# A change to a kernel

A Trainium2 kernel in raw Bass. Each change is traced through the code before it is run; then its result is given, and at the end why.

## The inputs

From the reference program:

~~~python
D_MODEL = 1024
BATCH = 1
SEQ = 256
DEPTH = 2
CHUNK = 64
EPS = 1e-6
CONV_CH = D_MODEL // 2
CONV_WIDTH = 31
GLA_HEADS = 4
GLA_DK = D_MODEL // 16
GLA_DV = D_MODEL // 8
GLA_GATE_RANK = 16
GLA_GATE_TAU = 16.0
FOX_HEADS = 16
FOX_HD = D_MODEL // FOX_HEADS
Q_BLOCK = 128
PEER_HEADS = 8
PEER_NKEYS = 128
PEER_N = PEER_NKEYS * PEER_NKEYS
PEER_QDIM = 256
PEER_TOPK = 16
PEER_TOKEN_BLOCK = 128
EVEN_IN = 2 * CONV_CH + 2 * GLA_HEADS * GLA_DK + 2 * GLA_HEADS * GLA_DV + GLA_GATE_RANK
ODD_IN = 3 * FOX_HEADS * FOX_HD + FOX_HEADS
DEPTH_2 = 1
N_Q_HEADS = 8
N_KV_HEADS = 2
HEAD_DIM = 64
Q_GROUP = N_Q_HEADS // N_KV_HEADS
ATT_WIDTH = N_Q_HEADS * HEAD_DIM
KV_WIDTH = N_KV_HEADS * HEAD_DIM
WINDOW = 128
ATT_BLOCK = 128
SGU_WIDTH = D_MODEL // 2
SGU_GROUPS = 8
SGU_GROUP_DIM = SGU_WIDTH // SGU_GROUPS
SGU_CHUNK = 128
N_BRANCHES = 2
IN_WIDTH = ATT_WIDTH + 2 * KV_WIDTH + 2 * SGU_WIDTH + N_BRANCHES * D_MODEL
D_FF = 256 * ((8 * D_MODEL // 3 + 255) // 256)
def setup_inputs(seed=0):
    out = dict(first_inputs(seed))
    for name, value in second_inputs(seed + 1).items():
        if name != "x":
            out[name + "_2"] = value
    return out
def setup_inputs(seed=0):
    import zlib
    import numpy as np
    out = dict(_drawn_inputs(seed))
    spreads = {}
    factors = {'ev_conv_ln_b': 4.533,
     'ev_gate_b': 2.918,
     'od_q_norm_g': 4.445,
     'od_k_norm_g': 4.658,
     'ffn_norm': 3.79,
     'q_norm_2': 8.0,
     'k_norm_2': 8.0,
     'sinks_2': 115.264,
     'sgu_norm_2': 5.371,
     'conv_b_2': 4.786,
     'b_s_2': 3.157,
     'ffn_norm_2': 2.836}
    for name, (base, spread) in spreads.items():
        noise = np.random.default_rng([zlib.crc32(name.encode()), seed]).standard_normal(out[name].shape)
        drawn = base * np.exp(spread * noise) if base else spread * noise
        out[name] = jnp.asarray(drawn.astype(out[name].dtype))
    for name, factor in factors.items():
        out[name] = (out[name] * factor).astype(out[name].dtype)
    return out
~~~

## The kernel

This version passes the check below. Parts that the changes do not touch are left out, as marked.

~~~python
from contextlib import ExitStack
import numpy as np
import concourse.bass as bass
from concourse import mybir
F32 = mybir.dt.float32
F32R = mybir.dt.float32r
BF16 = mybir.dt.bfloat16
F16 = mybir.dt.float16
I32 = mybir.dt.int32
U16 = mybir.dt.uint16
U32 = mybir.dt.uint32
ALU = mybir.AluOpType
ACT = mybir.ActivationFunctionType
AX = mybir.AxisListType
P = 128
T = 256
TB = T // P
D = 1024
KC = D // P
# ... lines 20 to 22 left out
RING = 3
BODY = 6
# ... lines 25 to 35 left out
FH, HD = 16, 64
PH, NK, TOPK = 8, 128, 16
NEG_BIG = -3.0e38
QH, KVH, GROUP = 8, 2, 4
SG, SGD = 8, 64
# ... lines 41 to 47 stand in the diff
    ctx = ExitStack()
    with ctx:
        def sb(name, shape, dt=F32):
# ... lines 51 to 53 left out
        bank = [ctx.enter_context(nc.psum_tensor(f"bank{i}", [P, 512], F32)) for i in range(8)]
# ... lines 55 to 61 left out
        one = sb("one", [P, 1])
# ... lines 63 to 67 left out
        qk_gain = sb("qk_gain", [P, 4])
# ... lines 69 to 102 left out
        def b3(ap, n):
            return ap.rearrange("p (a b) -> p a b", a=n)
        xv, sqv = b3(xT[:, :], KC), b3(sq, KC)
        x_both = b3(x_parts[:, :], KC)
        xh, xl = x_both[:, :, 0:T], x_both[:, :, T:2 * T]
# ... lines 108 to 138 left out
        o_qk, o_sq = carve(16 * T), carve(16 * T)
        o_n = o_sq
        o_v = carve(TB * D)
        o_z = [carve(T) for _ in range(6)]
        fx_tab = carve(FH * 3 * P)
# ... lines 144 to 146 left out
        fx_y = carve(TB * D)
# ... lines 148 to 153 left out
        s_qk, s_sq, s_n = carve(6 * T), carve(6 * T), carve(6 * T)
# ... lines 155 to 184 left out
        rows_dram = nc.dram_tensor("rows_dram", (FH, T), F32).ap()
        names = """gains_loaded ev_raw ev_squares ev_turned ev_tokens ev_blank ev_tables_loaded tables_loaded keys_loaded od_tables_loaded sb_tables_loaded stored
# ... lines 187 to 198 left out
            sb_sq sb_sum sb_log sb_root sb_qk_ready sgu_mean sgu_log gate_open sgu_root sgu_v_ready sgu_w_ready
# ... lines 200 to 202 left out
        x_quarter = [sem(f"x_quarter{i}") for i in range(4)]
        POOL, DVE, WHOLE = range(3)
        HALF = NK // 2
# ... lines 206 to 213 stand in the diff
                ("sb_in_c", "sb_in", 24, POOL), ("sb_ab", "sb_ab", 8, POOL), ("sb_out", "sb_out", 8, POOL),
                ("up", "up", 4, (POOL, DVE)), ("up_b", "up", 2 * FC - 4, DVE), ("down", "down", FC, DVE)]
        starts, maker = {}, []
        for name, _, count, who in RUNS:
            starts[name] = len(maker)
            maker += [who[j % 2] if isinstance(who, tuple) else who for j in range(count)]
# ... lines 220 to 228 left out
        def unit_bank(u):
            return bank[u % UNITS]
# ... lines 231 to 245 left out
        def _(sp):
            def load(src, k):
                dst = ring[:, k % RING, :]
                sp.dma_start(b3(dst, 2) if len(src.shape) == 3 else dst, src).then_inc(slot_loaded[k % RING], 16)
            def stream(name, array, count):
                k0, at = starts[name], 0
# ... lines 252 to 257 stand in the diff
                    return a[array][j]
                while (array, at) in loaded:
                    at += 1
                loaded.update((array, at + j) for j in range(count))
                done = 0
                while done < min(RING, count):
                    if k0 + done >= RING:
                        sp.wait_ge(*low_bits(k0 + done - RING))
                    load(piece(at + done), k0 + done)
                    if k0 + done == 0:
# ... lines 268 to 274 stand in the diff
                            sp.wait_ge(*low_bits(k0 + j, i))
                            load(a[array][bass.ds(i * BODY + (at + done + j), 1)].rearrange("o p n -> (o p) n"), k0 + done + j)
                    done += BODY * loops
                for j in range(done, count):
# ... lines 279 to 301 left out
        def _(pool):
# ... lines 303 to 324 left out
            def low(k, i=0, w=0):
                pool.wait_ge(g["w_hi_done"], i * BODY + highs_up_to(k))
                pool.tensor_tensor(w_lo[:, k % RING, :], ring[:, k % RING, :], w_hi[:, k % RING, :].bitcast(F32),
                                   ALU.subtract).then_inc(g["lo_pool"], 1)
# ... lines 329 to 338 left out
            def lows(name, first, end):
                k0 = starts[name] + first
                loops = (end - first) // BODY
                if loops > 1:
                    with pool.Fori(0, loops) as i:
                        for j in range(BODY):
                            if maker[k0 + j] == POOL:
                                low(k0 + j, i)
                else:
                    loops = 0
                for j in range(BODY * loops, end - first):
                    if maker[k0 + j] == POOL:
                        low(k0 + j)
            pool.memset(e_at, 0.0).then_inc(g["ev_blank"], 1)
            for layer in range(2):
                lows(f"wq{layer}", 0, 16)
                pool.wait_ge(g["x_lo_done"], (4, 16)[layer])
# ... lines 356 to 364 left out
                            quadruple(layer, groups * half + 3 + q, i)
                    for m in range(3 + 3 * loops, groups):
                        quadruple(layer, groups * half + m)
# ... lines 368 to 374 stand in the diff
                        step(pool.affine_select(out=tab[:, :, dst], in_=tab[:, :, src], compare_op=ALU.is_ge, fill=-1e30,
# ... lines 376 to 381 stand in the diff
                    lows("sb_in", 0, RING)
                    pool.wait_ge(g["x_ready"], 4 * 4)
# ... lines 384 to 406 left out
        def _(act):
# ... lines 408 to 410 left out
            def high(k, i=0):
# ... lines 412 to 415 left out
                if last >= 0:
                    act.wait_ge(g["pieces_used"], i * BODY + (last + 1))
                A(w_hi[:, k % RING, :], ring[:, k % RING, :], ACT.Copy).then_inc(g["w_hi_done"], 1)
            def highs(to):
                while nh[0] < min(to, total_pieces):
                    if maker[nh[0]] != WHOLE:
                        high(nh[0])
                    nh[0] += 1
            def split(src, ready):
                if n[0]:
                    act.wait_ge(g["pieces_used"], n[0])
                for j in range(4):
                    ready(j)
                    A(xh[:, 2 * j:2 * j + 2, :], b3(src[:, j * 512:(j + 1) * 512], 2), ACT.Copy).then_inc(g["x_hi_done"], 1)
            def raw_norm(k, each, units):
                def square(j):
                    act.wait_ge(g["x_ready"], 4 * (k - 1) + j + 1)
                    A(sq[:, j * 512:(j + 1) * 512], xT[:, j * 512:(j + 1) * 512], ACT.Square).then_inc(g["norm_squared"], 1)
                def raw(j):
# ... lines 435 to 441 left out
                act.wait_ge(g["pieces_used"], n[0])
# ... lines 443 to 454 left out
                A(bank[4][:, T:2 * T], rr, ACT.Copy).then_inc(g["root_spread"], 1)
# ... lines 456 to 458 left out
                for j in range(4):
# ... lines 460 to 462 left out
                    else:
                        act.wait_ge(g["pieces_used"], n[0])
                    A(xh[:, 2 * j:2 * j + 2, :], b3(h32[:, j * 512:(j + 1) * 512], 2), ACT.Copy).then_inc(g["x_hi_done"], 1)
                highs(n[0] + 2)
                if k != G_FFN2:
                    act.wait_ge(g["units_out"], u[0])
            def roots(pairs, count, log, done, value, sums_ready=None):
                for k, (dst, sums) in enumerate(pairs):
                    if sums_ready:
                        act.wait_ge(g[sums_ready], value + k + 1)
                    A(dst, sums, ACT.Ln, bias=eps[:, 0:1], scale=1.0 / count).then_inc(g[log], 1)
                if sums_ready:
                    highs(n[0] + 3)
                for k, (dst, _) in enumerate(pairs):
                    act.wait_ge(g[log], value + k + 1)
                    A(dst, dst, ACT.Exp, scale=-0.5).then_inc(g[done], 1)
            def unit(outs, func=ACT.Copy, pieces=2, scale=1.0, view=None):
                n[0] += pieces
                highs(n[0] + 2)
                act.wait_ge(g["pieces_used"], n[0])
                src = unit_bank(u[0])[:, 0:pieces * T]
                if view:
                    src = view(src)
                A(outs, src, func, scale=scale).then_inc(g["units_out"], 1)
                u[0] += 1
            def token_major(dst, width, j):
                return dst.rearrange("p (b n) -> p b n", b=TB)[:, :, j * T:(j + 1) * T]
            def unit_loop(units, dst_of, func=ACT.Copy):
                loops = units // UNITS
                highs(n[0] + 2)
                if func != ACT.Copy:
                    nc.scalar.preload_act_table(func)
                if loops:
                    with act.Fori(0, loops) as i:
                        for q in range(UNITS):
                            for j in range(2):
                                high(n[0] + 2 * q + 2 + j, i)
                            act.wait_ge(g["pieces_used"], i * BODY + (n[0] + 2 * q + 2))
                            A(dst_of(i, q), unit_bank(u[0] + q)[:, :], func).then_inc(g["units_out"], 1)
                n[0] += BODY * loops
                nh[0] += BODY * loops
                u[0] += UNITS * loops
                for q in range(units % UNITS):
                    unit(dst_of(loops, q), func)
# ... lines 507 to 596 left out
            def experts(layer):
                raw_norm(1 + 2 * layer, layer == 1, 8)
                for s in range(8):
                    act.wait_ge(g["key_scored"], 8 * layer + s + 1)
                    A(sco[:, s * 512:(s + 1) * 512], bank[4 + s % 4][:, :], ACT.Copy).then_inc(g["scores_out"], 1)
                def gelu(s, i=0):
                    act.wait_ge(g["summed"], i * BODY + (NK * layer + 2 * s + 2))
                    v = big[:, bass.ds(i * BODY * T + s * 512, 512)]
                    A(v, v, ACT.Gelu).then_inc(g["units_out"], 1)
                def second_half(p, i=0):
                    act.wait_ge(g["pieces_used"], i * BODY + (of_u[layer] + p + 1))
                    A(half_at(p), expert_bank(p)[:, T:2 * T],
                      ACT.Copy).then_inc(g["copied"], 1)
# ... lines 610 to 645 left out
                def v_chunk(k, i=0):
                    A(xh[:, (first_v + k) % RING, :], big[:, bass.ds(i * BODY * T + k * T, T)], ACT.Copy).then_inc(g["ax_hi"], 1)
# ... lines 648 to 671 left out
            def attention(p, filler):
                def exps(h):
                    S, PR, sm = p["s"][h % 2], p["p"][h % 2], p["small"][:, (h % 2) * 8:(h % 2) * 8 + 8]
                    act.wait_ge(g["at_masked"], p["base"] + h + 1)
                    A(PR[:, 0:P], S[:, 0:P], ACT.Exp, bias=sm[:, 0:1], accum_out=sm[:, 2:3])
                    A(PR[:, P:3 * P], S[:, P:3 * P], ACT.Exp, bias=sm[:, 1:2], accum_out=sm[:, 3:4])
                    last = A(sm[:, 4:6], sm[:, 0:2], ACT.Exp, bias=sinks[:, h:h + 1])
                    last.then_inc(g["at_exped"], 1)
                exps(0)
                for h in range(p["heads"]):
# ... lines 682 to 688 left out
                    A(p["pt"][h % 2], bank[6][:, 0:3 * P], ACT.Copy).then_inc(g["at_pt"], 1)
                    if h % 2:
                        act.wait_ge(g["at_mixed"], c + 1)
                        A(p["y"][:, h // 2, :], bank[7][:, 0:T], ACT.Copy).then_inc(g["at_y"], 1)
            def fox():
                def exps(h):
                    S, PR, top = fx_s[h % 4], fx_p[h % 4], fx_max[:, (h % 4) * 2:(h % 4) * 2 + 2]
                    act.wait_ge(g["fox_masked"], h + 1)
                    A(PR[:, 0:P], S[:, 0:P], ACT.Exp, bias=top[:, 0:1], scale=-1.0, accum_out=fox_sum(fx_sum, h, 0))
                    A(PR[:, P:3 * P], S[:, P:3 * P], ACT.Exp, bias=top[:, 1:2], scale=-1.0,
                      accum_out=fox_sum(fx_sum, h, 1)).then_inc(g["fox_exped"], 1)
                def turned_out(h):
                    act.wait_ge(g["fox_turned"], h + 1)
                    A(fx_pt[h % 4], bank[h % 4][:, 0:3 * P], ACT.Copy).then_inc(g["fox_pt_act"], 1)
                def high_half(half):
                    for j in range(2):
# ... lines 705 to 744 stand in the diff
            raw_norm(G_MIX2, False, 3)
            unit(s_v, pieces=1)
            act.wait_ge(g["units_out"], u[0])
            for s in range(3):
                A(s_sq[:, s * 512:(s + 1) * 512], s_qk[:, s * 512:(s + 1) * 512], ACT.Square).then_inc(g["sb_sq"], 1)
# ... lines 750 to 768 left out
            act.wait_ge(g["units_out"], u[0])
# ... lines 770 to 779 left out
            def half_out(m, j, i=0):
                act.wait_ge(g["pieces_used"], i * BODY + (n[0] + 2 * m + j + 1))
                if m >= 5:
                    act.wait_ge(g["ff_in"], i * BODY + (2 * (m - 5) + j + 1))
                A(f_half[(2 * m + j) % BODY], bank[f_bank[m % 3][j]][:, T:2 * T], ACT.Copy).then_inc(g["ff_half"], 1)
            def last_tap(m, i=0):
                if m < 2:
                    act.wait_ge(g["units_out"], u[0] + m + 1)
# ... lines 788 to 819 left out
            def down_chunk(k, i=0):
                A(xh[:, (first_down + k) % RING, :], f_act[:, bass.ds(i * BODY * T + k * T, T)], ACT.Copy).then_inc(g["ax_hi"], 1)
# ... lines 822 to 848 left out
        def _(dve):
# ... lines 850 to 857 left out
            xs, ax = [0], [0]
            def low_pair(src, j):
                dve.wait_ge(g["x_hi_done"], 4 * xs[0] + j + 1)
                c = slice(2 * j, 2 * j + 2)
                V.tensor_tensor(xl[:, c, :], b3(src, KC)[:, c, :], xh[:, c, :].bitcast(F32), ALU.subtract).then_inc(g["x_lo_done"], 1)
# ... lines 863 to 866 left out
            def low(k, i=0):
                dve.wait_ge(g["w_hi_done"], i * BODY + highs_up_to(k))
                V.tensor_tensor(w_lo[:, k % RING, :], ring[:, k % RING, :], w_hi[:, k % RING, :].bitcast(F32),
                                ALU.subtract).then_inc(g["lo_dve"], 1)
# ... lines 871 to 980 left out
            V.tensor_tensor(e_glr, unit_bank(0)[:, 0:T], rr, ALU.mult).then_inc(g["units_out"], 1)
# ... lines 982 to 1148 left out
            def top16(vals, idx, src, groups, width, every, keep_up):
                done = [0]
# ... lines 1151 to 1170 left out
            def experts(layer):
# ... lines 1172 to 1175 left out
                def keep_up(to=None):
                    to = added[0] + 1 if to is None else to
# ... lines 1178 to 1189 left out
                for tb in range(TB):
# ... lines 1191 to 1223 left out
                    V.tensor_tensor(slot3[:, (2 * TB + tb) * P:(2 * TB + tb + 1) * P].rearrange("p (h k) -> p h k", h=PH),
                                    cvv, cvv[:, :, 0:1].to_broadcast([P, PH, 16]), ALU.subtract).then_inc(g["gate_shifted"], 1)
# ... lines 1226 to 1282 left out
                with dve.Fori(0, groups // 3) as i:
                    for q in range(3):
# ... lines 1285 to 1287 left out
                        if q == 0:
                            dve.wait_ge(g["units_out"], u[0] - 32)
# ... lines 1290 to 1302 left out
                src = lambda k, i: big[:, bass.ds(i * BODY * T + k * T, T)]
# ... lines 1304 to 1311 left out
                dve.wait_ge(g["units_out"], u[0])
# ... lines 1313 to 1321 left out
                low(k0 + HALF - 1)
                chunk(k0, HALF - 1, src)
                ax[0] += HALF
                accumulated(f"v{layer}b", HALF, lambda k, i: src(HALF + k, i))
# ... lines 1326 to 1332 stand in the diff
                step(V.tensor_scalar(o_z[3], o_z[0], 0.0, None, ALU.min))
                settle()
                dve.wait_ge(g["od_z_log"], 1)
                step(V.tensor_tensor(o_z[4], o_z[2], o_z[3], ALU.subtract))
                settle()
                step(V.memset(o_z[0], 1.0))
                settle()
                V.tensor_tensor_scan(o_z[5], o_z[0], o_z[4], 0.0, ALU.mult, ALU.add).then_inc(g["od_bias_ready"], 1)
            def fox():
                def mask(h):
                    S, top = fx_s[h % 4], fx_max[:, (h % 4) * 2:(h % 4) * 2 + 2]
                    tab = fx_tab[:, h * 3 * P:(h + 1) * 3 * P]
                    dve.wait_ge(g["fox_score"], h + 1)
                    for b, cols in enumerate((slice(0, P), slice(P, 3 * P))):
                        last = V.tensor_tensor_reduce(S[:, cols], bank[h % 4][:, cols], tab[:, cols], -1.0, -NEG_BIG,
                                                      ALU.add, ALU.min, top[:, b:b + 1])
                    last.then_inc(g["fox_masked"], 1)
                def turned_out(h):
                    dve.wait_ge(g["fox_turned"], h + 1)
                    V.tensor_copy(fx_pt[h % 4], bank[h % 4][:, 0:3 * P]).then_inc(g["fox_pt_dve"], 1)
                def scale_half(half):
                    dve.wait_ge(g["fox_mixed"], 8 * half + 8)
# ... lines 1355 to 1364 stand in the diff
                        c = slice(2 * j, 2 * j + 2)
# ... lines 1366 to 1387 stand in the diff
                    if h < p["heads"]:
                        c = p["base"] + h
                        S, sm = p["s"][h % 2], p["small"][:, (h % 2) * 8:(h % 2) * 8 + 8]
# ... lines 1391 to 1396 left out
                        first = V.tensor_reduce(sm[:, 0:1], S[:, 0:P], AX.X, ALU.max, negate=True)
# ... lines 1398 to 1412 left out
            o_out = lambda s: b3(o_qk[:, s * 512:(s + 1) * 512], 2)
            raw_norm(G_OD, False, [("low", 2), ("low", 3), ("root", 0), ("h", 0), (o_out, 0), ("low", 4), ("low", 5), (o_out, 1), ("low", 6),
                                   ("split", 0), ("split", 1), ("split", 2), ("split", 3), (o_out, 2)])
# ... lines 1416 to 1426 stand in the diff
            n[0] += 25
            residual(8, True)
            experts(1)
            s_out = lambda s: b3(s_qk[:, s * 512:(s + 1) * 512], 2)
            raw_norm(G_MIX2, False, [("low", 3), ("root", 0), ("h", 0), (s_out, 0), ("low", 4), ("low", 5), (s_out, 1),
# ... lines 1432 to 1434 left out
            dve.wait_ge(g["units_out"], u[0] + 6)
            for tb in range(TB):
                v = s_gv[:, tb * 512:(tb + 1) * 512]
# ... lines 1438 to 1444 stand in the diff
                V.scalar_tensor_tensor(s_vn[:, tb * 512:(tb + 1) * 512], s_gv[:, tb * 512:(tb + 1) * 512],
                                       s_small[:, 6 + tb:7 + tb], s_norm, ALU.mult, ALU.mult).then_inc(g["sgu_v_ready"], 1)
# ... lines 1447 to 1453 left out
            dve.wait_ge(g["units_out"], u[0] + 8)
# ... lines 1455 to 1458 left out
            dve.wait_ge(g["units_out"], u[0])
            n[0] += 31
            gates = s_gate.rearrange("p (b c t) -> p b c t", b=2, c=KC)
            for c in range(KC):
                dve.wait_ge(g["pieces_used"], n[0] + c + 1)
# ... lines 1464 to 1545 left out
        def _(pe):
# ... lines 1547 to 1551 left out
            def raw_units(k, each, units):
# ... lines 1553 to 1559 left out
                def released(dst, w, ready):
                    hi, lo, low_ready = w
                    low_ready()
                    for c in range(KC):
                        rows = slice(c * P, (c + 1) * P)
# ... lines 1565 to 1572 left out
                for s in range(units):
# ... lines 1574 to 1577 left out
                    if u[0] >= UNITS:
                        pe.wait_ge(g["units_out"], u[0] - UNITS + 1)
                    for j in range(2):
# ... lines 1581 to 1583 left out
                        else:
                            last = features(dst, w, (wait("raw_hi"), wait("raw_lo")) if s == j == 0 else None)
                        last.then_inc(g["pieces_used"], 1)
# ... lines 1587 to 1590 left out
            xs, ax, sums = [0], [0], [0]
# ... lines 1592 to 1595 left out
            def weights_in_turn(at, i):
                k = n[0] + at
                pe.wait_ge(g["w_hi_done"], i * BODY + highs_up_to(k))
                return w_hi[:, k % RING, :], w_lo[:, k % RING, :], lambda: pe.wait_ge(*low_bits(k, i))
            def next_split():
                base = 4 * xs[0]
                xs[0] += 1
                def wait(half):
                    return lambda c: None if c % 2 else pe.wait_ge(g[half], base + c // 2 + 1)
                return wait("x_hi_done"), wait("x_lo_done")
            def features(dst, w, ready=None):
                hi, lo, low_ready = w
                rows = [slice(c * P, (c + 1) * P) for c in range(KC)]
                if ready:
                    low_ready()
                for c in range(KC):
                    if ready:
                        ready[0](c)
                    mm(dst, hi[:, rows[c]], xh[:, c, :], start=(c == 0), stop=False)
                    if ready:
                        mm(dst, lo[:, rows[c]], xh[:, c, :], start=False, stop=False)
                    else:
                        mm(dst, hi[:, rows[c]], xl[:, c, :], start=False, stop=False)
                if not ready:
                    low_ready()
                for c in range(KC):
                    if ready:
                        ready[1](c)
                        last = mm(dst, hi[:, rows[c]], xl[:, c, :], start=False, stop=(c == KC - 1))
                    else:
                        last = mm(dst, lo[:, rows[c]], xh[:, c, :], start=False, stop=(c == KC - 1))
                return last
            def tokens(dst, w, ready=None):
                hi, lo, low_ready = w
                low_ready()
                for b in range(TB):
                    for c in range(KC):
                        rows, t = slice(c * P, (c + 1) * P), slice(b * P, (b + 1) * P)
                        mm(dst[:, t], xh[:, c, t], hi[:, rows], start=(c == 0), stop=False)
# ... lines 1635 to 1647 stand in the diff
                            mm(dst, xh[:, 4 * j + c, t], hi[:, cols], start=first, stop=False, skip_group_check=True)
# ... lines 1649 to 1655 stand in the diff
                    last.then_inc(g["pieces_used"], 1)
                n[0] += 2
                u[0] += 1
            def unit(make, pieces=2, at=0, q=0, i=0, ready=None):
                if u[0] + q >= UNITS:
                    pe.wait_ge(g["units_out"], i * UNITS + (u[0] + q - UNITS + 1))
                for j in range(pieces):
                    w = weights_in_turn(at + j, i)
                    make(unit_bank(u[0] + q)[:, j * T:(j + 1) * T], w, ready if j == 0 else None).then_inc(g["pieces_used"], 1)
            def one_unit(make, pieces=2, ready=None):
                unit(make, pieces, ready=ready)
                n[0] += pieces
                u[0] += 1
            def unit_loop(units):
                loops = units // UNITS
                if loops:
                    with pe.Fori(0, loops) as i:
                        for q in range(UNITS):
                            unit(features, 2, 2 * q, q, i)
                n[0] += BODY * loops
                u[0] += UNITS * loops
                for q in range(units % UNITS):
                    one_unit(features)
            def wide(dst, k, i=0, ready=None, freeing=False):
                pe.wait_ge(g["w_hi_done"], i * BODY + highs_up_to(k))
                hi, lo = w_hi[:, k % RING, :], w_lo[:, k % RING, :]
                rows = [slice(c * P, (c + 1) * P) for c in range(KC)]
# ... lines 1683 to 1706 left out
                last.then_inc(g["pieces_used"], 1)
# ... lines 1708 to 1721 left out
            def add_to_stream():
                ready = next_split()
                for j in range(8):
                    w = weights_in_turn(0, 0)
                    features(bank[4 + j // 2][:, (j % 2) * T:(j % 2 + 1) * T], w, ready if j == 0 else None).then_inc(g["pieces_used"], 1)
                    n[0] += 1
            def clear_banks():
                any_finite = ident[:, :].bitcast(BF16)
                for j in range(4):
                    for half in range(2):
                        mm(bank[4 + j][:, half * T:(half + 1) * T], zeros[:, :], any_finite, start=(half == 0), stop=False,
                           skip_group_check=True)
            def accumulate(count, spread=None, final=True, peeled=0):
                def piece(at, i=0, final=False):
                    hi, lo = weights(at, i)
# ... lines 1737 to 1745 left out
                    last.then_inc(g["pieces_used"], 1)
# ... lines 1747 to 1813 left out
            def level(at, lv):
# ... lines 1815 to 1822 left out
                for f in range(2):
                    for b in range(TB):
                        for r in range(2):
                            rows = slice(64 * r, 64 * r + 64)
# ... lines 1827 to 1861 left out
            for c, dst in ((0, bank[7][:, 0:256]), (2, bank[7][:, 256:512]), (1, bank[6][:, 0:256])):
                for h in range(GH):
                    rows = slice(64 * (c % 2), 64 * (c % 2) + 64)
# ... lines 1865 to 1873 left out
            def outputs(r):
                rows = slice(64 * r, 64 * r + 64)
# ... lines 1876 to 1894 left out
            for j in range(8):
# ... lines 1896 to 1908 left out
                last.then_inc(g["pieces_used"], 1)
# ... lines 1910 to 1921 left out
            def experts(layer):
                raw_units(1 + 2 * layer, layer == 1, 8)
                pe.wait_ge(g["units_out"], u[0])
# ... lines 1925 to 1933 left out
                ready = next_split()
# ... lines 1935 to 1980 left out
            def attention(p, filler):
                def score(h):
                    c = p["base"] + h
                    rows = slice(64 * (h % 2), 64 * (h % 2) + 64)
# ... lines 1985 to 2011 left out
                    mm(dst, p["v"](0, h), PT[:, 0:T], start=True, stop=False)
                    mm(dst[:, P:T], p["v"](1, h), PT[:, T:3 * P], start=False, stop=True).then_inc(g["at_mixed"], 1)
# ... lines 2014 to 2020 stand in the diff
                    for lo, b, keys in ((0, 0, P), (P, 1, 2 * P)):
                        for h in (2 * j, 2 * j + 1):
                            at = 64 * (h % 2)
                            last = mm(bank[h % 4][:, lo:lo + keys], qk[at:at + 64, j, b * P:(b + 1) * P],
                                      qk[at:at + 64, 8 + j, 0:keys], start=True, stop=True)
                            if b:
                                last.then_inc(g["fox_score"], 1)
# ... lines 2028 to 2032 left out
                def mix(h):
                    pe.wait_ge(g["fox_pt_dve" if h % 2 else "fox_pt_act"], h // 2 + 1)
                    PT, cols = fx_pt[h % 4], slice((h % 8) * HD, (h % 8 + 1) * HD)
                    y = [bank[4 + 2 * (h // 8) + b][:, cols] for b in range(TB)]
                    v = [o_v[:, b * D + h * HD:b * D + h * HD + HD] for b in range(TB)]
                    mm(y[0], PT[:, 0:P], v[0], start=True, stop=True)
# ... lines 2039 to 2086 stand in the diff
            pe.wait_ge(g["units_out"], u[0] - UNITS + 1)
            pe.wait_ge(g["h_ready"], KC * G_MIX2)
            for b in range(TB):
                for c in range(KC):
                    last = mm(unit_bank(u[0])[:, b * P:(b + 1) * P], b3(h32, KC)[:, c, b * P:(b + 1) * P],
                              ring[:, n[0] % RING, c * P:(c + 1) * P], start=(c == 0), stop=(c == KC - 1))
            last.then_inc(g["pieces_used"], 1)
            n[0] += 1
            u[0] += 1
            ready = next_split()
            for c in range(KC):
                ready[0](c)
                ready[1](c)
            for s in range(2):
                token_unit()
            for s in range(2):
# ... lines 2103 to 2109 stand in the diff
            pe.wait_ge(g["sb_qk_ready"], 3)
            for gr in range(SG):
                for b in range(TB):
# ... lines 2113 to 2118 left out
            pe.wait_ge(g["units_out"], u[0])
            ready = next_split()
            for c in range(KC):
                if c >= 4:
                    pe.wait_ge(g["merged_out"], c - 3)
                hi, lo = weights(0, 0)
                for half in range(2):
                    for k in range(4 * half, 4 * half + 4):
# ... lines 2127 to 2129 left out
                        dst, rows = bank[c % 4][:, half * T:(half + 1) * T], slice(k * P, (k + 1) * P)
# ... lines 2131 to 2133 left out
                last.then_inc(g["pieces_used"], 1)
# ... lines 2135 to 2138 left out
            def up_unit(m, at, i=0, ready=None):
                for j in range(2):
                    if m >= 5:
                        pe.wait_ge(g["ff_in"], i * BODY + (2 * (m - 5) + j + 1))
                    elif m >= 3:
                        pe.wait_ge(g["units_out"], u[0])
                    wide(bank[f_bank[m % 3][j]], n[0] + at + j, i, None if j else ready, (m, j) == (FC - 1, 1))
            ready = next_split()
# ... lines 2147 to 2161 left out
def columns(w, order=None):
# ... lines 2163 to 2172 left out
def layout(i):
# ... lines 2174 to 2203 left out
    o["qk_gain"] = np.stack([np.tile(np.asarray(v)[0], 2) for v in
# ... lines 2205 to 2216 left out
    both = np.arange(2 * FC).reshape(2, FC).T.reshape(-1)
# ... lines 2218 to 2234 left out
~~~

## The check

Each version is built for the chip and then run in the instruction-level simulator with its race detector on. The run must end, and the outputs must be finite and agree with the reference within bounds. A version can fail by a data race, a semaphore race, a deadlock, NaN or inf, wrong values, a read of memory that it has not written, or a refusal by the build. The simulator fills memory that was never written with NaN and refuses most reads of bytes that still belong to an earlier tile.

## Change 1, to the kernel above

~~~diff
--- before.py
+++ after.py
@@ -41,7 +41,9 @@
 D_FF = 2816
 FC = D_FF // P
 FAR = 1e33
-SUM_GROUPS = [(0, 1, 2), (3, 4, 5), (6, 7), ()]
+SUM_ORDER = (0, 4, 1, 5, 2, 6, 3, 7)
+SUM_GROUPS = [(0, 1, 2), (3, 4, 5), (6, 7)]
+OD_ORDER = tuple(range(6)) + (16,) + tuple(range(6, 16)) + tuple(range(17, 25))
 G_EV, G_PEER0, G_OD, G_PEER1, G_MIX2, G_FFN2 = range(6)
 NORMS = 6
 def build(nc, a, out):
@@ -206,8 +208,8 @@
         RUNS = [("ev_in", "ev_in", 21, WHOLE), ("ev_out", "ev_out", 8, WHOLE),
                 ("wq0", "wq0", 16, POOL), ("u0", "u0", HALF, POOL), ("u0b", "u0", HALF, DVE),
                 ("v0", "v0", HALF, DVE), ("v0b", "v0", HALF, DVE),
-                ("od_in", "od_in", 2, POOL), ("od_in_b", "od_in", 12, DVE),
-                ("od_in_c", "od_in", 11, POOL), ("od_out", "od_out", 8, POOL),
+                ("od_in", "od_in", 2, POOL), ("od_in_b", "od_in", 15, DVE),
+                ("od_in_c", "od_in", 8, POOL), ("od_out", "od_out", 8, POOL),
                 ("wq1", "wq1", 16, POOL), ("u1", "u1", HALF, POOL), ("u1b", "u1", HALF, DVE),
                 ("v1", "v1", HALF, DVE), ("v1b", "v1", HALF, DVE),
                 ("sb_in", "sb_in", 3, POOL), ("sb_in_b", "sb_in", 3, DVE), ("sb_in_v", "sb_in", 1, WHOLE),
@@ -252,6 +254,8 @@
                 def piece(j):
                     if array == "ev_in":
                         return a[array][EV_ORDER[j]]
+                    if array == "od_in":
+                        return a[array][OD_ORDER[j]]
                     if array == "ev_out":
                         half, pair = 1 - j // 4, 2 * (j % 4)
                         return a[array][pair:pair + 2, :, half * 512:(half + 1) * 512].rearrange("o p n -> p o n")
@@ -268,7 +272,7 @@
                         for j in range(4):
                             sp.dma_start(xT[:, j * 512:(j + 1) * 512], a["x"][:, j * 512:(j + 1) * 512]).then_inc(x_quarter[j], 16)
                     done += 1
-                loops = (count - done) // BODY if not array.startswith("ev_") else 0
+                loops = (count - done) // BODY if not array.startswith("ev_") and array != "od_in" else 0
                 if loops:
                     with sp.Fori(0, loops) as i:
                         for j in range(BODY):
@@ -368,7 +372,6 @@
                 if layer == 0:
                     lows("od_in", 0, 2)
                     pool.wait_ge(g["x_ready"], 4 * 2)
-                    lows("od_in_c", 0, 11)
                     pool.wait_ge(g["fox_rows_spread"], 16)
                     tab = fx_tab.rearrange("p (h c t) -> p h c t", h=FH, c=3)
                     for dst, src in ((0, 1), (2, 2)):
@@ -376,6 +379,7 @@
                                                 base=0, pattern=[[0, FH], [-1, P]], channel_multiplier=1))
                     settle()
                     pool.memset(neg_row[:, 0:1], 0.0).then_inc(g["fox_table_ready"], 1)
+                    lows("od_in_c", 0, 8)
                     pool.wait_ge(g["od_qk_ready"], 8)
                     lows("od_out", 0, 8)
                 else:
@@ -705,40 +709,54 @@
                         act.wait_ge(g["fox_back"], 2 * half + j + 1)
                         c = slice(4 * half + 2 * j, 4 * half + 2 * j + 2)
                         A(xh[:, c, :], b3(bank[(4, 0)[half] + j][:, :], 2), ACT.Copy).then_inc(g["x_hi_done"], 1)
+                roots([(o_n[:, s * 512:(s + 1) * 512], bank[6 + k][:, :]) for k, s in enumerate(SUM_ORDER[6:])], HD,
+                      "od_log", "od_root", 6, "od_sum")
+                for h in range(4):
+                    exps(h)
+                n[0] += 2
                 act.wait_ge(g["pieces_used"], n[0])
+                A(token_major(o_v, D, 3), b3(bank[4][:, :], TB), ACT.Copy).then_inc(g["units_out"], 1)
+                u[0] += 1
                 for j in range(FH // 2):
-                    exps(2 * j)
-                    if j:
-                        turned_out(2 * j - 2)
-                    exps(2 * j + 1)
-                turned_out(FH - 2)
-                high_half(0)
+                    turned_out(2 * j)
+                    if j + 2 < FH // 2:
+                        exps(2 * j + 4)
+                        exps(2 * j + 5)
+                    if 1 <= j <= RING:
+                        highs(n[0] + j)
+                    if j == 6:
+                        high_half(0)
                 high_half(1)
             experts(0)
             raw_norm(G_OD, False, 3)
-            unit_loop(5, lambda i, q: o_qk[:, bass.ds(i * 1536 + (3 * 512 + q * 512), 512)])
             unit(o_z[0], pieces=1)
+            def o_unit(s):
+                unit(o_qk[:, s * 512:(s + 1) * 512])
+            o_unit(3)
             act.wait_ge(g["od_z_in"], 1)
             A(o_z[1], o_z[0], ACT.Abs).then_inc(g["act_step"], 1)
             act.wait_ge(g["act_step"], 3)
             A(o_z[1], o_z[1], ACT.Exp, scale=-1.0).then_inc(g["act_step"], 1)
             act.wait_ge(g["act_step"], 4)
             A(o_z[2], o_z[1], ACT.Ln, bias=1.0).then_inc(g["od_z_log"], 1)
+            o_unit(4)
+            act.wait_ge(g["od_bias_ready"], 1)
+            act.dma_start(rows_dram, o_z[5][0:FH, :]).then_inc(g["fox_rows_out"], 16)
+            o_unit(5)
+            act.wait_ge(g["fox_rows_out"], 16)
+            act.dma_start(fx_tab.rearrange("p (h t) -> p h t", h=FH)[:, :, P:3 * P],
+                          rows_dram.partition_broadcast(P)).then_inc(g["fox_rows_spread"], 16)
+            o_unit(6)
+            o_unit(7)
             act.wait_ge(g["units_out"], u[0])
-            for j in range(4):
-                for s in SUM_GROUPS[j]:
-                    A(o_sq[:, s * 512:(s + 1) * 512], o_qk[:, s * 512:(s + 1) * 512], ACT.Square).then_inc(g["od_sq"], 1)
+            for j in range(3):
+                for k in SUM_GROUPS[j]:
+                    v = slice(SUM_ORDER[k] * 512, (SUM_ORDER[k] + 1) * 512)
+                    A(o_sq[:, v], o_qk[:, v], ACT.Square).then_inc(g["od_sq"], 1)
                 unit(token_major(o_v, D, j), view=lambda s: b3(s, TB))
-                if j == 0:
-                    act.wait_ge(g["od_bias_ready"], 1)
-                    act.dma_start(rows_dram, o_z[5][0:FH, :]).then_inc(g["fox_rows_out"], 16)
-                if j == 1:
-                    act.wait_ge(g["fox_rows_out"], 16)
-                    act.dma_start(fx_tab.rearrange("p (h t) -> p h t", h=FH)[:, :, P:3 * P],
-                                  rows_dram.partition_broadcast(P)).then_inc(g["fox_rows_spread"], 16)
-                roots([(o_n[:, s * 512:(s + 1) * 512], bank[4 + s % 4][:, :]) for s in SUM_GROUPS[j]], HD,
-                      "od_log", "od_root", 3 * j, "od_sum")
-            highs(n[0] + 3)
+                if j < 2:
+                    roots([(o_n[:, SUM_ORDER[k] * 512:(SUM_ORDER[k] + 1) * 512], bank[4 + k % 4][:, :]) for k in SUM_GROUPS[j]], HD,
+                          "od_log", "od_root", 3 * j, "od_sum")
             fox()
             others(8)
             experts(1)
@@ -1326,7 +1344,7 @@
                 residual(NK, False)
             experts(0)
             def log_sigmoid_rows():
-                dve.wait_ge(g["units_out"], u[0] + 9)
+                dve.wait_ge(g["units_out"], u[0] + 4)
                 dve.wait_ge(g["od_tables_loaded"], 16)
                 V.tensor_scalar(o_z[0], o_z[0], o_fb[:, 0:1], None, ALU.add).then_inc(g["od_z_in"], 1)
                 dve.wait_ge(g["od_z_in"], 1)
@@ -1355,10 +1373,11 @@
                     inv = fx_inv[:, 16 * half:16 * half + 16]
                     step(V.reciprocal(inv, fx_sum[:, 16 * half:16 * half + 16]))
                     settle()
-                    for b in range(TB):
-                        of_head = inv[:, 8 * b:8 * b + 8].rearrange("p (h o) -> p h o", o=1).to_broadcast([P, 8, HD])
-                        V.tensor_tensor(b3(fx_y[:, b * D + half * 512:b * D + half * 512 + 512], 8),
-                                        b3(bank[4 + 2 * half + b][:, :], 8), of_head, ALU.mult).then_inc(g["fox_scaled"], 1)
+                    for q in range(2):
+                        for b in range(TB):
+                            of_head = inv[:, 8 * b + 4 * q:8 * b + 4 * q + 4].rearrange("p (h o) -> p h o", o=1).to_broadcast([P, 4, HD])
+                            V.tensor_tensor(b3(fx_y[:, b * D + half * 512 + q * T:b * D + half * 512 + (q + 1) * T], 4),
+                                            b3(bank[4 + 2 * half + b][:, q * T:(q + 1) * T], 4), of_head, ALU.mult).then_inc(g["fox_scaled"], 1)
                 def low_half(half):
                     for j in (2 * half, 2 * half + 1):
                         dve.wait_ge(g["x_hi_done"], 4 * xs[0] + j + 1)
@@ -1366,22 +1385,24 @@
                         V.tensor_tensor(xl[:, c, :], b3(bank[(4, 0)[half] + j % 2][:, :], 2), xh[:, c, :].bitcast(F32),
                                         ALU.subtract).then_inc(g["x_lo_done"], 1)
                 settle()
+                for h in range(4):
+                    mask(h)
                 for j in range(FH // 2):
-                    mask(2 * j)
-                    if j:
-                        turned_out(2 * j - 1)
-                    mask(2 * j + 1)
+                    turned_out(2 * j + 1)
+                    if j + 2 < FH // 2:
+                        mask(2 * j + 4)
+                        mask(2 * j + 5)
                     if j == 5:
                         scale_half(0)
-                turned_out(FH - 1)
+                    if j == 6:
+                        low_half(0)
                 scale_half(1)
-                low_half(0)
                 low_half(1)
                 xs[0] += 1
-            def head_norm(first, count, raw, dst, gain, root, ready):
-                for s in range(first, count):
+            def head_norm(order, raw, dst, gain, root, ready):
+                for k, s in enumerate(order):
                     v = dst[:, s * 512:(s + 1) * 512]
-                    dve.wait_ge(g[root], s + 1)
+                    dve.wait_ge(g[root], k + 1)
                     V.scalar_tensor_tensor(v, raw[:, s * 512:(s + 1) * 512], gain(s), v, ALU.mult, ALU.mult).then_inc(g[ready], 1)
             def attention(p):
                 for h in range(p["heads"] + 1):
@@ -1416,11 +1437,13 @@
             dve.wait_ge(g["tables_loaded"], 32)
             step(V.tensor_scalar(qk_gain[:, 0:1], qk_gain[:, 0:1], HD ** -0.5, None, ALU.mult))
             step(V.tensor_scalar(qk_gain[:, 2:3], qk_gain[:, 2:3], HD ** -0.5, None, ALU.mult))
-            for k in range(5, 12):
+            for k in range(5, 8):
                 low(starts["od_in_b"] + k)
             log_sigmoid_rows()
+            for k in range(8, 15):
+                low(starts["od_in_b"] + k)
             of_qk = lambda s: qk_gain[:, 0:1] if s < 4 else qk_gain[:, 1:2]
-            head_norm(0, 8, o_qk, o_n, of_qk, "od_root", "od_qk_ready")
+            head_norm(SUM_ORDER, o_qk, o_n, of_qk, "od_root", "od_qk_ready")
             dve.wait_ge(g["fox_table_ready"], 1)
             fox()
             u[0] += 13
@@ -1438,7 +1461,7 @@
                 step(V.tensor_tensor(s_gv2[:, tb * 512:(tb + 1) * 512], v, v, ALU.mult))
             settle()
             V.tensor_reduce(s_small[:, 0:2], b3(s_gv2, TB), AX.X, ALU.add).then_inc(g["sgu_mean"], 1)
-            head_norm(0, 3, s_qk, s_n, lambda s: qk_gain[:, 2:3] if s < 2 else qk_gain[:, 3:4],
+            head_norm(range(3), s_qk, s_n, lambda s: qk_gain[:, 2:3] if s < 2 else qk_gain[:, 3:4],
                       "sb_root", "sb_qk_ready")
             dve.wait_ge(g["sgu_root"], 1)
             for tb in range(TB):
@@ -1635,13 +1658,15 @@
                         mm(dst[:, t], xl[:, c, t], hi[:, rows], start=False, stop=False)
                         last = mm(dst[:, t], xh[:, c, t], lo[:, rows], start=False, stop=(c == KC - 1))
                 return last
-            def token_unit():
+            def token_unit(to=None):
                 if u[0] >= UNITS:
                     pe.wait_ge(g["units_out"], u[0] - UNITS + 1)
+                if to is None:
+                    to = unit_bank(u[0])
                 for j in range(2):
                     hi, lo, low_ready = weights_in_turn(j, 0)
                     for b in range(TB):
-                        dst, t = unit_bank(u[0])[:, b * T:(b + 1) * T], slice(b * P, (b + 1) * P)
+                        dst, t = to[:, b * T:(b + 1) * T], slice(b * P, (b + 1) * P)
                         for c in range(4):
                             cols = slice(c * T, (c + 1) * T)
                             first = j == 0 and b == 0 and c == 0
@@ -1649,7 +1674,7 @@
                             mm(dst, xl[:, 4 * j + c, t], hi[:, cols], start=False, stop=False, skip_group_check=True)
                     low_ready()
                     for b in range(TB):
-                        dst, t = unit_bank(u[0])[:, b * T:(b + 1) * T], slice(b * P, (b + 1) * P)
+                        dst, t = to[:, b * T:(b + 1) * T], slice(b * P, (b + 1) * P)
                         for c in range(4):
                             cols = slice(c * T, (c + 1) * T)
                             last = mm(dst, xh[:, 4 * j + c, t], lo[:, cols], start=False, stop=False, skip_group_check=True)
@@ -2014,7 +2039,7 @@
             def fox():
                 qk = b3(o_n, 16)
                 def scores(j):
-                    pe.wait_ge(g["od_qk_ready"], 4 + j // 2 + 1)
+                    pe.wait_ge(g["od_qk_ready"], 2 * (j // 2) + 2)
                     if j >= 2:
                         pe.wait_ge(g["fox_pt_act"], j - 1)
                         pe.wait_ge(g["fox_pt_dve"], j - 1)
@@ -2039,48 +2064,77 @@
                     mm(y[1], PT[:, P:2 * P], v[0], start=True, stop=False)
                     mm(y[1], PT[:, 2 * P:3 * P], v[1], start=False, stop=True).then_inc(g["fox_mixed"], 1)
                 def back(half):
-                    pe.wait_ge(g["fox_scaled"], 2 * half + 2)
                     for j in range(2):
+                        pe.wait_ge(g["fox_scaled"], 4 + 2 * (j + 1) if half else 4)
                         for c in (4 * half + 2 * j, 4 * half + 2 * j + 1):
                             for b in range(TB):
                                 at = (c % 2) * T + b * P
                                 last = nc.tensor.transpose(bank[(4, 0)[half] + j][:, at:at + P],
                                                            fx_y[:, b * D + c * P:b * D + (c + 1) * P], ident[:, :])
                         last.then_inc(g["fox_back"], 1)
+                ready = next_split()
+                def projected(j, half, w, ready=None):
+                    hi, lo, low_ready = w
+                    low_ready()
+                    dst = bank[4 + j // 2][:, (j % 2) * T:(j % 2 + 1) * T]
+                    for c in range(4 * half, 4 * half + 4):
+                        if ready:
+                            ready[0](c)
+                        rows = slice(c * P, (c + 1) * P)
+                        mm(dst, hi[:, rows], xh[:, c, :], start=(c == 0 and j % 2 == 0), stop=False, skip_group_check=True)
+                        mm(dst, lo[:, rows], xh[:, c, :], start=False, stop=False, skip_group_check=True)
+                    for c in range(4 * half, 4 * half + 4):
+                        if ready:
+                            ready[1](c)
+                        last = mm(dst, hi[:, c * P:(c + 1) * P], xl[:, c, :], start=False, stop=False, skip_group_check=True)
+                    return last
+                pe.wait_ge(g["units_out"], u[0])
                 scores(0)
+                scores(1)
+                pe.wait_ge(g["od_log"], 5)
+                token_unit(bank[4])
                 for j in range(FH // 2):
-                    if j + 1 < FH // 2:
-                        scores(j + 1)
                     turn(2 * j)
                     turn(2 * j + 1)
+                    if j == 1:
+                        pe.wait_ge(g["units_out"], u[0])
                     if j:
                         mix(2 * j - 2)
                         mix(2 * j - 1)
-                back(0)
+                    if j + 2 < FH // 2:
+                        scores(j + 2)
+                    if j == 6:
+                        back(0)
+                w = [weights_in_turn(j, 0) for j in range(RING)]
+                projected(0, 0, w[0], ready)
                 mix(FH - 2)
                 mix(FH - 1)
+                projected(1, 0, w[1])
+                projected(2, 0, w[2])
                 back(1)
-                pe.wait_ge(g["x_lo_done"], 4 * xs[0] + 2)
-            def head_sums(s, src, done, mean):
-                if s >= 4:
-                    pe.wait_ge(g[mean], s - 3)
+                for j in range(RING):
+                    projected(j, 1, w[j], None if j else ready).then_inc(g["pieces_used"], 1)
+                n[0] += RING
+                for j in range(RING, 8):
+                    features(bank[4 + j // 2][:, (j % 2) * T:(j % 2 + 1) * T], weights_in_turn(0, 0)).then_inc(g["pieces_used"], 1)
+                    n[0] += 1
+            def head_sums(k, s, src, done, mean):
+                if k >= 4:
+                    pe.wait_ge(g[mean], k - 3)
                 for rows in (slice(0, 64), slice(64, 128)):
-                    last = mm(bank[4 + s % 4][rows, :], one[rows, :].to_broadcast([64, 64]), src[rows, s * 512:(s + 1) * 512],
+                    last = mm(bank[4 + k % 4][rows, :], one[rows, :].to_broadcast([64, 64]), src[rows, s * 512:(s + 1) * 512],
                               start=True, stop=True)
                 last.then_inc(g[done], 1)
             experts(0)
             raw_units(G_OD, False, 3)
-            one_unit(features, ready=next_split())
-            unit_loop(4)
-            one_unit(features, 1)
-            for j in range(4):
+            one_unit(features, 1, ready=next_split())
+            unit_loop(5)
+            for j in range(3):
                 token_unit()
-                for s in SUM_GROUPS[j]:
-                    pe.wait_ge(g["od_sq"], s + 1)
-                    head_sums(s, o_sq, "od_sum", "od_log")
-            pe.wait_ge(g["units_out"], u[0])
+                for k in SUM_GROUPS[j]:
+                    pe.wait_ge(g["od_sq"], k + 1)
+                    head_sums(k, SUM_ORDER[k], o_sq, "od_sum", "od_log")
             fox()
-            add_to_stream()
             experts(1)
             raw_units(G_MIX2, False, 3)
             pe.wait_ge(slot_loaded[n[0] % RING], 16 * (n[0] // RING + 1))
@@ -2103,7 +2157,7 @@
                 one_unit(features)
             for s in range(3):
                 pe.wait_ge(g["sb_sq"], s + 1)
-                head_sums(s, s_sq, "sb_sum", "sb_log")
+                head_sums(s, s, s_sq, "sb_sum", "sb_log")
             one_unit(features)
             pe.wait_ge(g["sgu_v_ready"], 2)
             pe.wait_ge(g["sgu_w_ready"], 1)
~~~

### Trace

1. Hunks in order.
 - Constants: SUM_ORDER (0,4,1,5,2,6,3,7), SUM_GROUPS without its empty group, OD_ORDER.
 - RUNS: od_in split 2/15/8 instead of 2/12/11.
 - SP: od_in goes through OD_ORDER and is unrolled.
 - Pool: the od_in_c lows follow `fox_table_ready`.
 - ACT fox: late roots (banks 6, 7), four exps ahead, the fourth token unit from bank 4, early highs, `high_half(0)` at j=6. ACT od part: z unit first, row DMAs earlier, squares by SUM_ORDER.
 - DVE: waits `units_out` at u+4; `scale_half` in quarters; `low_half(0)` at j=6; head_norm takes an order; lows split 5..7 and 8..14.
 - PE: `token_unit(to)`, scores thresholds, back thresholds, `projected`, head_sums by k, and the x_lo_done wait and `add_to_stream` removed.

2. Piece counts. OD_ORDER holds 6+1+10+8 = 25 entries. Units consume 6 raw, 1 z, 10 for s=3..7 and 8 for tokens, also 25. The Fori load, which ignores the order, is shut off by `array != "od_in"`. DVE lows cover pieces 2..6 if the left-out raw_norm handles its ("low", n) entries as named, then 7..9 and 10..16. Pool takes 0, 1 and 17..24. The makers match.

3. Does the new DVE order deadlock around log_sigmoid?
 - ACT's z unit has n=7 and makes highs up to piece 8. `o_unit(3)` makes highs 9 and 10; high(10) needs piece 7 used, whose low is in the 5..7 group.
 - DVE low(9) needs only high(9), so DVE reaches `wait_ge(units_out, u+4)`, which is three raw units plus z.
 - ACT issues Abs, Exp and Ln before `o_unit(4)`, whose piece 10 needs a DVE low issued after the scan. The cycle does not form.
 - Pool waits for `fox_rows_spread`, which ACT issues before `o_unit(6)`; Pool's first moved low is piece 17, used only by the token units. No cycle there.

4. Sums. Group 0 has k=0,1,2 in banks 4, 5, 6; group 1 has k=3,4,5 in banks 7, 4, 5; group 2 has k=6,7 in banks 6, 7. `wait_ge(g[mean], k - 3)` frees each reused bank. The late ACT roots read `bank[6 + k]`, k=0,1, for s=3,7, which agrees. Scores j needs s=j//2 and 4+j//2, positions 2(j//2) and 2(j//2)+1, so `2 * (j // 2) + 2` is exact.

5. Fourth token unit in bank 4. The last reader there is the Ln of k=4, the fifth od_log, and PE waits for 5. ACT waits pieces_used 25 and then copies. PE waits `units_out, u[0]` at j==1 before mix(0) writes bank 4. Bank 5's Ln (k=5) precedes that copy on ACT, with its od_log waited on in roots. Closed.

6. Fox rotation.
 - scores(j+2) rewrites banks 2j%4 and (2j+1)%4 after pt counts j+1, exactly heads 2j and 2j+1.
 - exps(2j+5) overwrites fx_p[(2j+1)%4], while ACT has itself waited only for fox_turned 2j+1. It also waits fox_masked 2j+6, and that mask follows DVE `turned_out(2j+1)`, which waited 2j+2. Closed.
 - fx_pt[2j%4]: mix(2j-4) is issued an iteration before turn(2j), and matmuls complete in program order, as the Trainium skill's TensorE page states.

7. Scale and back. `scale_half(0)` at DVE j=5 waits fox_mixed 8, reached by PE at j=4. It raises fox_scaled to 4, and back(0) at PE j=6 waits 4, then transposes into banks 4 and 5. For half 1 the thresholds 6 and 8 match the q-outer order: chunks 4,5 need q=0 of both b. No fault.

8. Who reads banks 4 and 5 after back(0)? ACT `high_half(0)` copies `bank[(4, 0)[half] + j]` to xh and increments x_hi_done. DVE `low_half(0)` waits `x_hi_done, 4 * xs[0] + j + 1` and then reads `b3(bank[(4, 0)[half] + j % 2][:, :], 2)`, the whole of bank 4 for j=0, incrementing x_lo_done on completion. Bank 4 has two readers, and the DVE one starts only when ACT's is done.

9. Who writes bank 4 next? After its loop PE runs `projected(0, 0, w[0], ready)`, with `dst = bank[4 + j // 2][:, (j % 2) * T:...]` = bank 4, columns 0..255. For c=0 it calls `ready[0](0)`, which is x_hi_done ≥ base+1, then `mm(dst, hi..., xh[:, 0, :], start=True)`. `ready[1]`, the x_lo_done wait, is called only in the second loop, after eight matmuls into bank 4. Both PE's write and DVE's j=0 read of bank 4 are thus released by the same x_hi_done value.

10. Does another wait order the DVE read first?
 - The old `pe.wait_ge(g["x_lo_done"], 4 * xs[0] + 2)` is deleted.
 - DVE runs, at j=6, turned_out(13), then low_half(0), and at j=7 turned_out(15). PE before `projected(0, 0)` has waited for fox_pt_dve 7 in mix(13), which is turned_out(13), before low_half(0). The count 8 that would cover it is waited for in mix(15), issued after `projected(0, 0)`.
 - weights_in_turn waits for highs 25..27, ACT work at j ≤ 3. low_ready waits for Pool's low of piece 25, gated by od_qk_ready and w_hi_done.
 - turn(14) and turn(15) depend on exps, whose masks ended at DVE j=5. The turn body is left out; at j=7 ACT and DVE print nothing after low_half(0) that it could need.
 So nothing orders them. A PE write and a DVE read in one bank and quadrant is also a collision by the Trainium skill's PSUM page.

11. Remaining places. projected(2, 0) in bank 5 follows the x_lo_done base+1 and base+2 waits, so it is safe. projected(1, 0) starts nothing and relies on bits cleared by the start in bank 4, which is sound. features(3) starts in bank 5 only after projected(2) has finished. Banks 6 and 7 are rewritten after fox_scaled 8. back(1) uses banks 0 and 1, freed by fox_pt counts 7.

12. Weighing. Counts, orders and the new schedule hold, with no cycle seen. The one fault is the first pass of `projected(0, 0)` overwriting bank 4 while DVE `low_half(0)` may still be reading it. In many timings the read would finish first and values would come out right, but no semaphore orders the pair, so the race detector is expected to report it.

Verdict before the run: it fails with a data race (chance of passing: 6 in 100).

### Result

The version failed with a data race.

~~~text
PsumBankConflict: PSUM bank conflict (core 0): PE WRITE(bank4) and the earlier DVE READ(bank4) both use PSUM bank 4, partitions 0-31, and nothing orders them: the earlier instruction is DVE instruction #1412 and engine PE is only synchronized with DVE instructions through #1411.
Prior Instruction I-5966 : DVE TensorTensor wait:S[x_hi_done]>=9 out=[dt.float32r@x_parts_set+256:[[4096, 128], [512, 2], [1, 256]]] in=[dt.float32@bank4_set:[[512, 128], [1, 512]], dt.float32@x_parts_set:[[4096, 128], [512, 2], [1, 256]]] op=AluOpType.subtract  update:S[x_lo_done]++1
Current Instruction I-10624 :  PE Matmult wait:S[x_hi_done]>=9 out=[dt.float32@bank4_set:[[512, 128], [1, 256]]] in=[dt.float32r@x_parts_set:[[4096, 128], [1, 256]], dt.float32r@w_hi_set+2048:[[3072, 128], [1, 128]]] start_tensor_calc=True stop_tensor_calc=False tile_size=(128, 128) tile_position=(0, 0) 
~~~

## Trying a fix

Steps 9 and 10 found this: both printed instructions wait only for `x_hi_done` ≥ 9; DVE #1412 is the bank 4 read of `low_half(0)`, while PE is synchronized only through #1411. The repair is to make `x_lo_done` cover that read before the first bank 4 write.

~~~diff
--- before.py
+++ after.py
@@ -2107,4 +2107,5 @@
                         back(0)
                 w = [weights_in_turn(j, 0) for j in range(RING)]
+                ready[1](0)
                 projected(0, 0, w[0], ready)
                 mix(FH - 2)
~~~

`ready[1](0)` waits for the increment that #1412 itself makes, so bank 4 is free before the start matmul. Bank 5 keeps its cover from `ready[1](2)` ahead of `projected(2, 0)`. No cycle arises: `low_half(0)` needs only `high_half(0)`, hence `back(0)`, already issued by PE, and DVE's `turned_out(13)`, whose turn precedes it too. No count changes. The remaining risk is a second fault in the new schedule that this one hid, perhaps in left-out lines. Chance of passing: 86 in 100.

The patched version passed the check.

The run confirms the order: the added `ready[1](0)` holds PE's first bank 4 write until DVE's read of that bank has finished. It was not run on a chip. It cures the fault with the smallest count that covers the read; the bank 5 subtraction is still waited for later. Given up is only the overlap of the first pass's eight matmuls with the bank 4 subtraction.

## Why change 1 failed

The rule is from the Trainium skill's PSUM page: the uses that two engines make of one bank and quadrant must be ordered by a semaphore. Here PE's wait has to imply, directly or through other waits, that DVE's read has finished; a wait for the producer of PE's input alone does not.

Before the change, `pe.wait_ge(g["x_lo_done"], 4 * xs[0] + 2)` at the end of `fox()` gave that order ahead of `add_to_stream()`; the change deleted it.

A chip could be harmed too: where the two accesses overlap, they raise `PSUM_COLLISION` and the reads mostly return wrong data, and the write can destroy data not yet read.

The trace in hindsight. The forecast before the first run was right, and steps 8 to 10 decided it. Step 2 rested on the left-out raw_norm for pieces 2 to 6, and step 10 on the left-out body of turn. The message settles step 10's doubt, and the patched version, which keeps these parts, passes, so the check shows no further fault in the schedule of steps 3 to 7.

To carry over. When a change removes or narrows a wait between engines, check that each PSUM bank used after it is still ordered, directly or through other waits, after every earlier use by another engine in the same quadrant. Here that use is the DVE subtraction counted in `x_lo_done`, and the wait for the producer of the matmul's input does not cover it.
